# One hybrid block: gated LRU and pooling mixer, FFN, embedding gate

A Trainium2 kernel in Tile, and a series of changes to it. Each change is traced through the code, then its result is given.

The kernel runs one layer on transposed activations, in [P, T] tiles of 128 channels by 1024 tokens. Every operand of the weight products is split, by `hi` and `lo` or by `split_scaled`, into a rounded float32r part and its remainder, and `mm3` or `mm6` sums three products of these parts in PSUM banks. Large products go through `strassen`, seven products per pair of output blocks, whose operand sums, S2 apart, are built in place over halves of their source tiles. `drive` walks `units` and for each one runs the previous post, loads weights, issues their `second` and `first` parts, calls pre, steps the `background` generators and then emits the matmuls. Most working tiles share tag "a" with NA = 51 slots; Tile orders the engines by the accesses as the code writes them, so the order of the Python calls decides which value each read sees.

## The kernel

This version passes the check below.

~~~python
from collections import deque
from contextlib import ExitStack
import concourse.bass as bass
import concourse.tile as tile
from concourse import mybir
from concourse._compat import with_exitstack
F32 = mybir.dt.float32
BF16 = mybir.dt.bfloat16
F32R = mybir.dt.float32r
AF = mybir.ActivationFunctionType
ALU = mybir.AluOpType
ET = mybir.EngineType
P = 128
D = 1024
T = 1024
H = 512
KD = D // P
DFF = 2816
NJ = DFF // P
PLE = 256
KP = PLE // P
NG = 4
NH = 8
EPS = 1e-6
LRU_C = 8.0
NA = 51
NWARM = 10
NFIRST = 4
NHOLD = 4
CHUNKS = ((0, 3), (3, 7), (7, 11))
AHEAD = 3
LOADS = 2
RATE = 0.5
C_G1, C_BG, C_PS, C_CW, C_CB, C_BR, C_BI, C_LAM, C_G2, C_G3, C_GF = (
    0, 8, 24, 28, 60, 68, 76, 84, 92, 100, 108)
NCONST = 116
PRODUCT = {1: ("A11", "B11", "A"), 2: ("A12", "B21", "B"), 3: ("S4", "B22", "C"),
           4: ("A22", "T4", "A"), 5: ("S1", "T1", "C"), 6: ("S2", "T2", "A"), 7: ("S3", "T3", "A")}
class Unit:
    def __init__(self, wops, emit, post=None, pre=None, us=2.7):
        self.wops, self.emit, self.post, self.pre, self.us = wops, emit, post, pre, us
        self.ahead, self.loads = AHEAD, LOADS
        self.early = None
@with_exitstack
def hybrid_block(ctx: ExitStack, tc: tile.TileContext, xT, pT, vec, w_in, w_rgig, w_pool,
                 w_pproj, w_lru, w_out, w_fin, w_fout, w_pg, w_pp, outT):
    nc = tc.nc
    act, dve, pool, pe = nc.scalar, nc.vector, nc.gpsimd, nc.tensor
    cp = ctx.enter_context(tc.tile_pool(name="cp", bufs=1))
    ap_ = ctx.enter_context(tc.tile_pool(name="ap", bufs=1))
    dp = ctx.enter_context(tc.tile_pool(name="dp", bufs=1, space=bass.MemoryType.DRAM))
    pp = ctx.enter_context(tc.tile_pool(name="pp", bufs=8, space=bass.MemoryType.PSUM))
    ctx.enter_context(tc.manual_schedule(engines={ET.PE, ET.SP, ET.DVE, ET.Activation, ET.Pool}))
    def at(name, dt=F32):
        return ap_.tile([P, T], dt, name=name, tag="a", bufs=NA)
    def ps():
        return pp.tile([P, H], F32, name="ps", tag="ps")
    def spill(name):
        return dp.tile([P, T], F32, name=name, tag=name)
    LOW, HIGH = slice(0, H), slice(H, T)
    def store(out, x):
        pool.dma_start(out, x)
    warm = cp.tile([P, H], BF16, name="warm")
    dve.memset(warm, 1.0)
    wps = ps()
    for _ in range(NWARM):
        pe.matmul(wps, warm[:, :P], warm, start=True, stop=True)
    cv = cp.tile([P, NCONST], F32, name="cv")
    mean = cp.tile([P, 1], F32, name="mean")
    pool.memset(mean, 1.0 / D)
    ident = cp.tile([P, P], F32, name="ident")
    pool.memset(ident, 1.0)
    pool.affine_select(ident, ident, pattern=[[-1, P]], compare_op=ALU.is_equal, fill=0.0, base=0,
                       channel_multiplier=1)
    icnt = cp.tile([P, 16], F32, name="icnt")
    for t in range(16):
        pool.memset(icnt[:, t:t + 1], 1.0 / (t + 1))
    def col(base, i):
        return cv[:, base + i:base + i + 1]
    def hi(op, x):
        act.copy(op[:, :x.shape[1]], x)
    def lo(op, x):
        n = x.shape[1]
        dve.tensor_tensor(op[:, H:H + n], x, op[:, :n].bitcast(F32), ALU.subtract)
    def split(x, name):
        ops = at(name, F32R), at(name, F32R)
        for op, s in zip(ops, (LOW, HIGH)):
            hi(op, x[:, s])
        for op, s in zip(ops, (LOW, HIGH)):
            lo(op, x[:, s])
        return ops
    def split_scaled(x, scale, name):
        ops = at(name, F32R), at(name, F32R)
        for op, s in zip(ops, (LOW, HIGH)):
            act.activation(op[:, :H], x[:, s], AF.Copy, scale=scale)
        for op, s in zip(ops, (LOW, HIGH)):
            dve.scalar_tensor_tensor(op[:, H:], x[:, s], scale, op[:, :H].bitcast(F32), ALU.mult,
                                     ALU.subtract)
        return ops
    class Raw:
        def __init__(self, src):
            self.src, self.tile = src, None
        def load(self):
            if self.tile is None:
                n = self.src.shape[-1]
                self.tile = at("wr")
                nc.sync.dma_start(self.tile[:, :n], self.src)
    class Direct:
        def __init__(self, raw, a, b):
            self.raw, self.a, self.b = raw, a, b
        def load(self):
            self.raw.load()
        def first(self):
            self.x = self.raw.tile[:, self.a:self.b]
            self.op = at("w", F32R)
            hi(self.op, self.x)
        def second(self):
            lo(self.op, self.x)
            del self.x
    class PairOf:
        def __init__(self, src1, src2, shared, j):
            self.r1, self.r2 = Raw(src1), Raw(src2)
            self.shared, self.j = shared, j
            self.n = src1.shape[-1] // 2
        def place(self, name):
            n = self.n
            if name == "S2":
                t = self.shared[self.j // 2]
                return t[:, :n] if self.j % 2 == 0 else t[:, H:H + n]
            r, right = {"A11": (self.r1, 0), "S3": (self.r1, 0), "A12": (self.r1, 1), "S4": (self.r1, 1),
                        "A21": (self.r2, 0), "S1": (self.r2, 0), "A22": (self.r2, 1)}[name]
            return r.tile[:, right * n:(right + 1) * n]
        def operand(self, name):
            if name == "S2" and self.j // 2 not in self.shared:
                self.shared[self.j // 2] = at("s2")
            for f, out, a, b in {"S1": ((dve.tensor_sub, "S3", "A11", "A21"),
                                        (dve.tensor_add, "S1", "A21", "A22")),
                                 "S2": ((dve.tensor_sub, "S2", "A22", "S3"),),
                                 "S4": ((dve.tensor_sub, "S4", "A12", "S2"),)}.get(name, ()):
                f(self.place(out), self.place(a), self.place(b))
            return at("w", F32R), self.place(name)
    class Sum:
        def __init__(self, pair, name):
            self.pair, self.name = pair, name
        def load(self):
            if self.name in ("A11", "A12"):
                self.pair.r1.load()
            else:
                self.pair.r2.load()
        def first(self):
            self.op, self.x = self.pair.operand(self.name)
            hi(self.op, self.x)
        def second(self):
            lo(self.op, self.x)
            del self.x
    def mm3(bank, wop, c, xop, first, last, more=False):
        a, b = wop[:, c * P:(c + 1) * P], wop[:, H + c * P:H + (c + 1) * P]
        pe.matmul(bank, a, xop[:, :H], start=first, stop=False, skip_group_check=more)
        pe.matmul(bank, a, xop[:, H:], start=False, stop=False, skip_group_check=more)
        pe.matmul(bank, b, xop[:, :H], start=False, stop=last, skip_group_check=more)
    def mm6(banks, wop, c, xops, first, last):
        a, b = wop[:, c * P:(c + 1) * P], wop[:, H + c * P:H + (c + 1) * P]
        for w, s, f, e in ((a, LOW, first, False), (a, HIGH, False, False), (b, LOW, False, last)):
            for bank, xop in zip(banks, xops):
                pe.matmul(bank, w, xop[:, s], start=f, stop=e)
    background = deque()
    have = set()
    credit = [0.0]
    def step(g):
        try:
            return next(g)
        except StopIteration:
            background.remove(g)
            return 0.0
    def run_background(us):
        credit[0] = min(credit[0] + us, 3.0)
        waiting = []
        while credit[0] > 0:
            g = next((g for g in list(background)[:2] if g not in waiting), None)
            if g is None:
                return
            cost = step(g)
            if cost is None:
                waiting.append(g)
            else:
                credit[0] -= cost
                if g in background and len(background) > 1 and background[0] is g:
                    background[0], background[1] = background[1], background[0]
    def force(*keys):
        while any(k not in have for k in keys):
            assert background or inserted, keys
            for g in list(background)[:2]:
                step(g)
            while inserted:
                u = inserted.popleft()
                u.emit()
                u.post()
    def finish(g):
        for _ in g:
            pass
    units = []
    inserted = deque()
    def drive():
        wseq, place = [], {}
        for u in units:
            for w in u.wops:
                if id(w) not in place:
                    place[id(w)] = len(wseq)
                    wseq.append(w)
        loaded = made = done = 0
        at_w = -1
        before = None
        def after():
            if before is not None and before.post is not None:
                before.post()
        for u in units:
            while inserted:
                after()
                before = inserted.popleft()
                before.emit()
            after()
            before = u
            if u.early is not None:
                u.early()
            for w in u.wops:
                at_w = max(at_w, place[id(w)])
            last = min(at_w + u.ahead, len(wseq) - 1)
            while loaded < len(wseq) and loaded <= last + 1 + u.loads:
                wseq[loaded].load()
                loaded += 1
            while done < made and done <= last:
                wseq[done].second()
                done += 1
            while made < len(wseq) and made <= last + 1:
                wseq[made].first()
                made += 1
            while done <= at_w:
                wseq[done].second()
                done += 1
            if u.pre is not None:
                u.pre()
            run_background(u.us * RATE)
            u.emit()
        after()
    def add_square(x, ss, first):
        if first:
            act.activation(ss, x, AF.Square)
        else:
            sq = at("sq")
            act.activation(sq, x, AF.Square)
            dve.tensor_add(ss, ss, sq)
    class Rstd:
        def __init__(self, ss, t0=0, t1=T):
            self.ss, self.t0, self.t1, self.n = ss, t0, t1, (t1 - t0) // P
        def sums(self, last=None):
            n = self.n
            m = ps()
            for i in range(n):
                t = self.t0 + i * P
                pe.matmul(m[:, i:i + 1], self.ss[:, t:t + P], mean, start=True, stop=last is None)
                if last is not None:
                    pe.matmul(m[:, i:i + 1], last[:, i * P:(i + 1) * P], mean, start=False, stop=True)
            sm = cp.tile([P, 3, 8], F32, name="sm", tag="sm", bufs=3)
            v, r, t = (sm[:, i, :n] for i in range(3))
            dve.tensor_scalar(v, m[:, :n], EPS, None, ALU.add)
            act.activation(t, v, AF.Sqrt)
            dve.reciprocal(r, t)
            dve.tensor_mul(t, r, r)
            dve.tensor_mul(t, t, v)
            dve.tensor_scalar(t, t, -0.5, 1.5, ALU.mult, ALU.add)
            dve.tensor_mul(r, r, t)
            self.v, self.r = v, r
        def spread(self, r=None, keep=True):
            r = self.r if r is None else r
            rep = at("rstd") if keep else None
            for b in range(0, self.n, 4):
                bank = ps()
                n = min(4, self.n - b)
                for i in range(n):
                    pe.matmul(bank[:, i * P:(i + 1) * P],
                              r[:, b + i:b + i + 1].broadcast_to([P, P]), ident, start=True, stop=True)
                if not keep:
                    return bank
                act.copy(rep[:, self.t0 + b * P:self.t0 + (b + n) * P], bank[:, :n * P])
            return rep
    class Acts:
        def __init__(self, nk=4):
            self.op, self.a, self.b, self.done, self.nk = {}, {}, {}, set(), nk
            self.steps = [(n, k, s) for n in ORDER for k, s in
                          [(0, 0)] + [p for k in range(1, nk) for p in ((k, 0), (k - 1, 1))] + [(nk - 1, 1)]]
        def source(self, name, k):
            t = (self.b if name in ("B21", "B22") else self.a)[k]
            return t[:, HIGH if name in ("B22", "T3") else LOW]
        def run(self, name, k, second):
            if (name, k, second) in self.done:
                return
            self.done.add((name, k, second))
            x = self.source(name, k)
            if second:
                lo(self.op[name, k], x)
                return
            a = self.a[k]
            if name == "T1":
                dve.tensor_sub(x, a[:, HIGH], x)
            elif name == "T2":
                b = self.b[k]
                dve.tensor_sub(x, b[:, HIGH], x)
                dve.tensor_sub(a[:, HIGH], b[:, HIGH], a[:, HIGH])
            elif name == "T4":
                dve.tensor_sub(x, self.b[k][:, LOW], x)
            self.op[name, k] = at("x" + name, F32R)
            hi(self.op[name, k], x)
        def make(self, name, part=1.0):
            mine = [s for s in self.steps if s[0] == name]
            for s in mine[:-int(-len(mine) * part // 1)]:
                self.run(*s)
    ORDER = ("B11", "T1", "T2", "B21", "T3", "B22", "T4")
    QS = (1, 5, 6, 2, 7, 3, 4)
    def strassen(acts, pairs, out_of, pre=None, nk=4, last=None, groups=None):
        ws = []
        banks = {}
        outs = {}
        n = len(pairs)
        groups = groups or [3] + [2] * ((n - 6) // 2) + [3]
        for size in groups:
            shared = {}
            ws += [PairOf(*p, shared, j) for j, p in enumerate(pairs[len(ws):len(ws) + size])]
        def unit(i, q, where, j, size):
            wname, xname, bname = PRODUCT[q]
            w = Sum(ws[i], wname)
            def emit():
                if (i, bname) not in banks:
                    banks[i, bname] = ps()
                bank = banks[i, bname]
                first = q in (1, 2, 5)
                for k in range(nk):
                    mm3(bank, w.op, k, acts.op[xname, k], first and k == 0, k == nk - 1,
                        not first)
            def post():
                if i not in outs:
                    outs[i] = out_of(i)
                outs[i](q, banks[i, bname])
            u = Unit([w], emit, post, us=0.68 * nk)
            if pre is not None and where == 0:
                u.pre = lambda: pre(q, j, size)
            elif last is not None and where == len(groups) - 1:
                u.pre = lambda: last(q, j, size)
            return u
        i = 0
        for where, size in enumerate(groups):
            units.extend(unit(i + j, q, where, j, size) for q in QS for j in range(size))
            i += size
    def some_operands(acts, k, names):
        for name in names:
            if name == "T2":
                acts.run("T1", k, 0)
                acts.run("T1", k, 1)
            acts.run(name, k, 0)
            yield {"T1": 0.7, "T2": 1.4, "T4": 0.7}.get(name, 0.1)
            yield None
            acts.run(name, k, 1)
            yield 0.7
    def prepare(acts):
        def pre(q, j, size):
            at_q = QS.index(q)
            if j == 0:
                acts.make(ORDER[at_q])
            if at_q + 1 < len(ORDER):
                acts.make(ORDER[at_q + 1], part=(j + 1) / size)
        return pre
    class Plain:
        def __init__(self, then1, then2):
            self.then = then1, then2
            self.z, self.left = None, {2, 3}
        def __call__(self, q, bank):
            if self.z is None:
                self.z = at("z"), at("z")
            self.left.discard(q)
            z1, z2 = self.z
            if q == 1:
                act.copy(z1[:, LOW], bank)
            elif q == 2:
                dve.tensor_add(z1[:, LOW], z1[:, LOW], bank)
            elif q == 6:
                act.copy(z1[:, HIGH], bank)
            elif q == 3:
                dve.tensor_add(z1[:, HIGH], z1[:, HIGH], bank)
            elif q == 5:
                act.copy(z2[:, HIGH], bank)
            elif q == 7:
                dve.tensor_add(z2[:, HIGH], z2[:, HIGH], bank)
            else:
                act.copy(z2[:, LOW], bank)
                self.then[1](z2)
            if q in (2, 3) and not self.left:
                self.then[0](z1)
    ps_raw = [at("pr") for _ in range(KP)]
    xk = [at("x") for _ in range(KD)]
    wpp_ops = [Direct(Raw(w_pp[m]), 0, PLE) for m in range(KD)]
    act.dma_start(cv, vec)
    for k in range(KD):
        nc.sync.dma_start(xk[k], xT[k])
    for k in range(KP):
        nc.sync.dma_start(ps_raw[k], pT[k])
        wpp_ops[k].load()
    for k in range(KP, KD):
        wpp_ops[k].load()
    ss1 = at("ss")
    for k in range(KD):
        add_square(xk[k], ss1, k == 0)
    pops = [(at("p", F32R), at("p", F32R)) for _ in ps_raw]
    for k in range(KP):
        for i in (0, 1):
            for f in (hi, lo):
                f(pops[k][i], ps_raw[k][:, (LOW, HIGH)[i]])
        wpp_ops[k].first()
        wpp_ops[k].second()
    for w in wpp_ops[KP:]:
        w.first()
        w.second()
    e_spill = [spill(f"e{m}") for m in range(KD)]
    norm1 = Rstd(ss1)
    state = {}
    def ple_unit(m):
        banks = []
        w = wpp_ops[m]
        def emit():
            if m == 0:
                norm1.sums()
            banks.extend((ps(), ps()))
            for k in range(KP):
                if k == 1 and m == 2:
                    state["rstd1"] = norm1.spread()
                for bank, xop in zip(banks, pops[k]):
                    mm3(bank, w.op, k, xop, k == 0, k == KP - 1)
        def post():
            e = at("e")
            act.copy(e[:, LOW], banks[0])
            act.copy(e[:, HIGH], banks[1])
            store(e_spill[m], e)
        u = Unit([], emit, post)
        if m < 2:
            u.ahead, u.loads = -2, 6
        else:
            u.ahead = min(2 * m - 4, AHEAD)
        return u
    beside = [ple_unit(m) for m in range(NFIRST, KD)]
    for m in range(NFIRST):
        units.append(ple_unit(m))
    xa = Acts()
    def normed(x, g):
        dve.scalar_tensor_tensor(x, x, g, state["rstd1"], ALU.mult, ALU.mult)
    prepare_x = prepare(xa)
    def pre_z(q, j, size):
        if q == 1 and j:
            for k in (2 * j - 2, 2 * j - 1):
                normed(xk[4 + k], col(C_G1, 4 + k))
                xa.b[k] = xk[4 + k]
        prepare_x(q, j, size)
        if q == 4:
            have.add("xa")
    sc = cp.tile([P, 8, NH], F32, name="sc")
    e_, d_, s_, s2, acc, mx, nsp, psp = (sc[:, i, :] for i in range(8))
    def softplus():
        while "xa" not in have:
            yield None
        lam = cv[:, C_LAM:C_LAM + NH]
        act.activation(e_, lam, AF.Abs)
        act.activation(e_, e_, AF.Exp, scale=-1.0)
        pool.tensor_scalar(d_, e_, 2.0, None, ALU.add)
        yield None
        dve.reciprocal(d_, d_)
        pool.tensor_mul(s_, e_, d_)
        pool.tensor_mul(s2, s_, s_)
        pool.tensor_scalar(acc, s2, 1.0 / 17, 1.0 / 15, ALU.mult, ALU.add)
        for q in (13, 11, 9, 7, 5, 3, 1):
            pool.tensor_mul(acc, acc, s2)
            pool.tensor_scalar(acc, acc, 1.0 / q, None, ALU.add)
        pool.tensor_mul(acc, acc, s_)
        pool.tensor_scalar(mx, lam, -1.0, 0.0, ALU.mult, ALU.max)
        pool.tensor_add(acc, acc, acc)
        pool.tensor_add(acc, acc, mx)
        pool.tensor_scalar(nsp, acc, -LRU_C, None, ALU.mult)
        pool.tensor_scalar(psp, acc, LRU_C, None, ALU.mult)
        yield 0.4
    def kept_operands(a, b, out, k, key):
        acts = Acts(1)
        acts.a[0], acts.b[0] = a, b
        for name in ORDER:
            acts.run(name, 0, 0)
            yield {"T1": 0.7, "T2": 1.4, "T4": 0.7}.get(name, 0.1)
            yield None
            acts.run(name, 0, 1)
            store(out[name, k], acts.op.pop((name, 0)).bitcast(F32))
            yield 0.7
        have.add((key, k))
    class Loaded:
        def __init__(self, src, key, k0, n, order, begin, step):
            self.src, self.key, self.k0, self.op = src, key, k0, {}
            self.order, self.begin, self.step, self.units = order, begin, step, 0
        def load_some(self, every=False):
            n = len(self.order) if every else int((self.units - self.begin) / self.step) + 1
            self.units += 1
            for name, k in self.order[len(self.op):max(n, 0)]:
                force((self.key, self.k0 + k))
                self.op[name, k] = at("l" + name, F32R)
                nc.sync.dma_start(self.op[name, k].bitcast(F32), self.src[name, self.k0 + k])
    gl_spill = [spill(f"gl{c}") for c in range(NH)]
    y_spill = [spill(f"y{c}") for c in range(NH)]
    g_spill = [spill(f"g{i}") for i in range(16)]
    m_spill = [spill(f"mx{i}") for i in range(NG)]
    def chain(c, z):
        while "xa" not in have:
            yield None
        if c % 2:
            for _ in range(5):
                yield None
        xc = at("xc")
        act.activation(xc, z, AF.Identity, scale=col(C_CW, 3 * NH + c), bias=col(C_CB, c))
        yield None
        for j in (2, 1, 0):
            d = 3 - j
            dve.scalar_tensor_tensor(xc[:, d:], z[:, :T - d], col(C_CW, j * NH + c), xc[:, d:],
                                     ALU.mult, ALU.add)
            if j == 2:
                wr = at("wrg")[:, :2 * P]
                nc.sync.dma_start(wr, w_rgig[c])
            yield 1.3
        w = at("wrgo", F32R)
        xo = {0: at("xc0", F32R)}
        hi(w, wr)
        hi(xo[0], xc[:, LOW])
        yield None
        lo(w, wr)
        lo(xo[0], xc[:, LOW])
        yield 1.1
        r, ig = at("r"), at("ig")
        def half(h):
            banks = []
            def emit():
                banks.extend((ps(), ps()))
                for i in (0, 1):
                    mm3(banks[i], w, i, xo[h], True, True)
            def post():
                s = (LOW, HIGH)[h]
                act.activation(r[:, s], banks[0], AF.Sigmoid, bias=col(C_BR, c))
                act.activation(ig[:, s], banks[1], AF.Sigmoid, bias=col(C_BI, c))
                have.add(("rg", c, h))
            return Unit([], emit, post)
        yield None
        inserted.append(half(0))
        xo[1] = at("xc1", F32R)
        hi(xo[1], xc[:, HIGH])
        yield None
        lo(xo[1], xc[:, HIGH])
        yield 0.7
        yield None
        inserted.append(half(1))
        while ("rg", c, 1) not in have:
            yield None
        th, q = at("th"), at("q")
        act.activation(th, r, AF.Tanh, scale=psp[:, c:c + 1])
        act.activation(r, r, AF.Exp, scale=nsp[:, c:c + 1])
        act.activation(q, r, AF.Square)
        dve.tensor_mul(ig, ig, xc)
        yield 1.2
        yield None
        dve.scalar_tensor_tensor(th, q, 1.0, th, ALU.add, ALU.mult)
        dve.tensor_scalar(th, th, 0.0, None, ALU.max)
        yield 1.9
        act.activation(th, th, AF.Sqrt)
        pool.memset(th[:, 0:1], 1.0)
        while ("gl", c) not in have:
            yield None
        gl = at("gl")
        nc.sync.dma_start(gl, gl_spill[c])
        yield None
        dve.tensor_mul(ig, ig, th)
        yield 1.2
        dve.tensor_tensor_scan(ig, r, ig, 0.0, ALU.mult, ALU.add)
        yield 2.3
        dve.tensor_mul(ig, ig, gl)
        yield 1.2
        store(y_spill[c], ig)
        have.add(("y", c))
    wpo = {}
    def pooling(gi, z):
        while "xa" not in have:
            yield None
        w = 2 << gi
        cur = z
        for i in range(gi + 1):
            d = 1 << i
            nxt = at("ws")
            pool.tensor_copy(nxt[:, :d], cur[:, :d])
            dve.tensor_add(nxt[:, d:], cur[:, d:], cur[:, :T - d])
            cur = nxt
            yield 1.3
        wr = at("wrp")[:, :P]
        nc.sync.dma_start(wr, w_pool[:, gi * P:(gi + 1) * P])
        dve.tensor_mul(cur[:, :w], cur[:, :w], icnt[:, :w])
        dve.tensor_sub(cur[:, :w], cur[:, :w], z[:, :w])
        dve.scalar_tensor_tensor(cur[:, w:], cur[:, w:], 1.0 / w, z[:, w:], ALU.mult, ALU.subtract)
        yield 1.6
        wo = at("wpo", F32R)
        xo = {0: at("pl0", F32R)}
        hi(wo, wr)
        hi(xo[0], cur[:, LOW])
        yield None
        lo(wo, wr)
        lo(xo[0], cur[:, LOW])
        yield 0.9
        mx_ = at("mx")
        def half(h):
            bank = []
            def emit():
                bank.append(ps())
                mm3(bank[0], wo, 0, xo[h], True, True)
            def post():
                act.activation(mx_[:, (LOW, HIGH)[h]], bank[0], AF.Copy, scale=col(C_PS, gi))
                if h == 1:
                    store(m_spill[gi], mx_)
                    have.add(("mx", gi))
            return Unit([], emit, post)
        yield None
        inserted.append(half(0))
        xo[1] = at("pl1", F32R)
        hi(xo[1], cur[:, HIGH])
        yield None
        lo(xo[1], cur[:, HIGH])
        yield 0.7
        yield None
        inserted.append(half(1))
        yield 0.1
    ZP, ZL, ZG, ZS = 0, 4, 12, 20
    def then(i):
        def lru(z):
            background.append(chain(i - ZL, z))
            if i == ZL + NH - 1:
                background.append(begin_mixed())
        def pool_(z):
            background.append(pooling(i, z))
        def gelu(z):
            act.activation(z, z, AF.Gelu_apprx_tanh)
            store(gl_spill[i - ZG], z)
            have.add(("gl", i - ZG))
        def gate(z):
            act.activation(z, z, AF.Sigmoid, bias=col(C_BG, i - ZS))
            store(g_spill[i - ZS], z)
        return gate if i >= ZS else gelu if i >= ZG else lru if i >= ZL else pool_
    zs = []
    rest = [(ZS + i, ZS + i + 1) for i in range(0, 16, 2)]
    rest[1:1] = [(ZP, ZP + 1)]
    rest[3:3] = [(ZP + 2, ZP + 3)]
    for c in range(0, NH, 2):
        zs += [(ZL + c, ZL + c + 1), (ZG + c, ZG + c + 1)] + rest[:2]
        rest = rest[2:]
    zs += rest
    background.append(softplus())
    def last_z(q, j, size):
        if q == 6:
            have.add("free")
    strassen(xa, [(w_in[a], w_in[b]) for a, b in zs],
             lambda i: Plain(then(zs[i][0]), then(zs[i][1])), pre_z, last=last_z)
    def early():
        for k in range(4):
            normed(xk[k], col(C_G1, k))
            xa.a[k] = xk[k]
            xa.run("B11", k, 0)
            if k:
                xa.run("B11", k - 1, 1)
        xa.run("B11", 3, 1)
    units[NFIRST].early = early
    for i, u in enumerate(beside):
        units.insert(NFIRST + 1 + 2 * i, u)
    def plain(srcs, nk, xs_of, done, pre=None, side=1, order=None):
        order = order or range(nk)
        mine = {}
        for m, src in enumerate(srcs):
            raws = Raw(src)
            banks = {}
            parts = [(a, min(a + 4, nk)) for a in range(0, nk, 4)]
            for a, b in parts:
                w = Direct(raws, a * P, b * P)
                def emit(m=m, w=w, a=a, b=b, banks=banks):
                    if a == 0:
                        banks[m] = ps(), ps()
                    xs = xs_of()
                    for k in order[a:b]:
                        mm6(banks[m], w.op, k % 4, xs[k], k == order[0], k == order[-1])
                def post(m=m, b=b, banks=banks):
                    if b == nk:
                        done(m, banks[m])
                def before(m=m, a=a):
                    if pre is not None:
                        pre(m, a)
                mine[m, a] = Unit([w], emit, post, before, us=1.36 * (b - a))
        seq = [(m, a) for a, b in parts for m in range(side)]
        seq += [(m, a) for m in range(side, len(srcs)) for a, b in parts]
        units.extend(mine[i] for i in seq)
    mixed, ys = {}, {}
    t0 = {}
    gate_of = {}
    def load_gate(i):
        gate_of[i] = at("g")
        nc.sync.dma_start(gate_of[i], g_spill[i])
    def reload(src, into, key, name):
        x = at(name)
        nc.sync.dma_start(x, src)
        yield None
        yield None
        ops = into[key] = at(name, F32R), at(name, F32R)
        hi(ops[0], x[:, LOW])
        hi(ops[1], x[:, HIGH])
        yield None
        lo(ops[0], x[:, LOW])
        lo(ops[1], x[:, HIGH])
        have.add((name, "op", key))
        yield 1.4
    def begin_mixed():
        while "free" not in have or any(("mx", g) not in have for g in range(NG)):
            yield None
        for gi in range(NG):
            background.append(reload(m_spill[gi], mixed, gi, "mx"))
        load_gate(0)
    def pre_pproj(m, a):
        if m == 0:
            force(*[("y", c) for c in range(NH)], *[("mx", "op", g) for g in range(NG)])
            for c in range(NH):
                background.append(reload(y_spill[c], ys, c, "y"))
        if m + 1 < KD:
            load_gate(m + 1)
    def done_pproj(m, banks):
        g = gate_of.pop(m)
        for b, s in zip(banks, (LOW, HIGH)):
            dve.tensor_mul(g[:, s], g[:, s], b)
        t0[m] = g
    plain([w_pproj[m] for m in range(KD)], NG, lambda: mixed, done_pproj, pre_pproj)
    ms = {}
    def pre_lru(m, a):
        if m == 0 and a == 0:
            force(*[("y", "op", c) for c in range(4)])
            load_gate(8)
        if m == 0 and a == 4:
            force(*[("y", "op", c) for c in range(4, NH)])
        if a == 0 and m + 1 < KD:
            load_gate(8 + m + 1)
    def done_lru(m, banks):
        g = gate_of.pop(8 + m)
        for b, s in zip(banks, (LOW, HIGH)):
            dve.tensor_mul(g[:, s], g[:, s], b)
        dve.tensor_add(g, g, t0.pop(m))
        ms[m] = split(g, "m")
    plain([w_lru[m] for m in range(KD)], KD, lambda: ys, done_lru, pre_lru, 2)
    h_spill = [spill(f"h{m}") for m in range(KD)]
    va = Acts()
    xr = {}
    def load_xr(m):
        xr[m] = at("xr")
        nc.sync.dma_start(xr[m], xT[m])
    def pre_out(m, a):
        if a == 0:
            if m == 0:
                state["ss2"] = at("ss")
                state["rep1"] = norm1.spread()
                load_xr(0)
            if m + 1 < KD:
                load_xr(m + 1)
    def residual(m):
        def then(z):
            h = xr.pop(m)
            for b, s in zip(z, (LOW, HIGH)):
                dve.tensor_add(h[:, s], h[:, s], b)
            store(h_spill[m], h)
            v = at("v")
            dve.scalar_tensor_tensor(v, h, col(C_G2, m), state["rep1"], ALU.mult, ALU.mult)
            if m % 2 == 0:
                va.a[m // 2] = v
                background.append(some_operands(va, m // 2, ("B11", "T1")))
            else:
                va.b[m // 2] = v
                background.append(some_operands(va, m // 2, ("T2",)))
            add_square(h, state["ss2"], m == 0)
            if m == KD - 1:
                state["norm2"] = Rstd(state["ss2"])
        return then
    plain([w_out[m] for m in range(KD)], KD, lambda: ms, lambda m, banks: residual(m)(banks), pre_out, 2)
    f_spill = [spill(f"f{j}") for j in range(NJ)]
    prepare_v = prepare(va)
    def pre_fin(q, j, size):
        prepare_v(q, j, size)
        if q == 5 and j == 0:
            state["norm2"].sums()
            n2 = state["norm2"]
            ratio = cp.tile([P, 8], F32, name="ratio")
            dve.reciprocal(ratio, norm1.r)
            dve.tensor_mul(ratio, ratio, n2.r)
            state["ratio"] = ratio
        if q == 7 and j == 0:
            state["rep2"] = state["norm2"].spread(state["ratio"])
        if q == 4:
            have.add("va")
    class Gated:
        def __init__(self, j):
            self.j, self.g, self.u, self.left = j, None, None, 7
        def __call__(self, q, bank):
            if self.g is None:
                self.g, self.u = at("fg"), at("fu")
            g, u = self.g, self.u
            if q == 1:
                act.copy(g[:, LOW], bank)
            elif q == 2:
                dve.tensor_add(g[:, LOW], g[:, LOW], bank)
            elif q == 6:
                act.copy(g[:, HIGH], bank)
            elif q == 3:
                dve.tensor_add(g[:, HIGH], g[:, HIGH], bank)
            elif q == 5:
                act.copy(u[:, HIGH], bank)
            elif q == 7:
                dve.tensor_add(u[:, HIGH], u[:, HIGH], bank)
            else:
                dve.tensor_mul(u[:, LOW], bank, state["rep2"][:, LOW])
            self.left -= 1
            if not self.left:
                background.append(self.last())
        def last(self):
            while "va" not in have:
                yield None
            rep, g, u = state["rep2"], self.g, self.u
            dve.tensor_mul(g, g, rep)
            act.activation(g, g, AF.Silu)
            dve.tensor_mul(u[:, HIGH], u[:, HIGH], rep[:, HIGH])
            yield 1.9
            yield None
            dve.tensor_mul(u, u, g)
            f_tile[self.j] = u
            yield 1.2
            if self.j % 2:
                k = self.j // 2
                background.append(kept_operands(f_tile.pop(2 * k), f_tile.pop(2 * k + 1), f_spill, k, "f"))
    f_tile = {}
    f_spill = {(n, k): dp.tile([P, T], F32, name=f"f{n}_{k}", tag=f"f{n}_{k}")
               for n in ORDER for k in range(NJ // 2)}
    hs, v2 = {}, {}
    class Residual:
        def __init__(self, c, i):
            self.c, self.i, self.left = c, i, [4, 3]
            if c == 0:
                for m in (2 * i, 2 * i + 1):
                    hs[m] = at("h")
            elif c == 1:
                self.h = at("hr"), at("hr")
                for m, h in zip((2 * i, 2 * i + 1), self.h):
                    nc.sync.dma_start(h, h_spill[m])
        def __call__(self, q, bank):
            h = hs[2 * self.i], hs[2 * self.i + 1]
            for t, s in {1: ((0, LOW),), 2: ((0, LOW),), 6: ((0, HIGH),), 3: ((0, HIGH),),
                         5: ((1, HIGH),), 7: ((1, HIGH),), 4: ((1, LOW),)}[q]:
                if self.c == 0 and q in (1, 5, 6, 4):
                    act.copy(h[t][:, s], bank)
                else:
                    dve.tensor_add(h[t][:, s], h[t][:, s], bank)
                self.left[t] -= 1
                if not self.left[t] and self.c == 1:
                    dve.tensor_add(h[t], h[t], self.h[t])
                if not self.left[t] and self.c == len(CHUNKS) - 1:
                    complete.append(2 * self.i + t)
                    if "room" in have:
                        some_v2()
    complete = deque()
    def some_v2():
        while complete:
            done_fout(complete.popleft())
    def done_fout(m):
        if "ss3" not in state:
            state["ss3"] = at("ss")
            first = True
        else:
            first = False
        v2[m] = split_scaled(hs[m], col(C_G3, m), "v2")
        add_square(hs[m], state["ss3"], first)
    chunks = [Loaded(f_spill, "f", k0, k1 - k0, [(n, k) for n in ORDER for k in range(k1 - k0)],
                     4 if k0 == 0 else 3, 1.1 if k0 == 0 else 0.8) for k0, k1 in CHUNKS]
    def next_chunk(c):
        def last(q, j, size):
            if c < len(CHUNKS):
                chunks[c].load_some()
                return
            if q == QS[3]:
                have.add("room")
            if "room" in have and complete:
                done_fout(complete.popleft())
        return last
    strassen(va, [(w_fin[j], w_fin[NJ + j]) for j in range(NJ)], Gated, pre_fin,
             last=next_chunk(0))
    for c, (k0, k1) in enumerate(CHUNKS):
        def pre_fout(q, j, size, c=c):
            chunks[c].load_some()
        strassen(chunks[c], [(w_fout[2 * i, :, k0 * 2 * P:k1 * 2 * P],
                              w_fout[2 * i + 1, :, k0 * 2 * P:k1 * 2 * P]) for i in range(KD // 2)],
                 lambda i, c=c: Residual(c, i), pre_fout, k1 - k0, next_chunk(c + 1), [2, 2])
    def run_all():
        while background:
            for g in list(background)[:2]:
                step(g)
    es = {}
    def load_e(m):
        es[m] = at("e")
        nc.sync.dma_start(es[m], e_spill[m])
    def ple_gate(m, s, bank, ss, last=False):
        hm = hs[m][:, s]
        g = state["gp"] = at("pg")
        g = g[:, :H]
        dve.tensor_mul(g, bank, state["rstd3"][:, s])
        act.activation(g, g, AF.Sigmoid)
        some()
        dve.tensor_mul(g, g, es[m][:, s])
        dve.tensor_add(hm, hm, g)
        if m == 0:
            act.activation(ss[:, s], hm, AF.Square)
        else:
            sq = at("sq")[:, :H]
            act.activation(sq, hm, AF.Square)
            some()
            if last:
                return sq
            dve.tensor_add(ss[:, s], ss[:, s], sq)
    def put_out(rstd4, m, s):
        hm = hs[m][:, s]
        dve.scalar_tensor_tensor(hm, hm, col(C_GF, m), rstd4, ALU.mult, ALU.mult)
        nc.sync.dma_start(outT[m, :, s], hm)
    todo = deque()
    def some():
        if todo:
            put_out(*todo.popleft())
    def pre_pg(m, a):
        if m == 0 and a == 0:
            run_all()
            state["ss4"] = at("ss4")
            load_e(0)
            load_e(1)
        elif a == 0 and m + 1 < KD:
            load_e(m + 1)
        if m == 0 and a == 4:
            state["norm3"] = Rstd(state["ss3"])
            state["norm3"].sums()
    def done_pg(m, banks):
        if "rstd3" not in state:
            state["rstd3"] = state["norm3"].spread()
        for b, s in zip(banks, (LOW, HIGH)):
            ple_gate(m, s, b, state["ss4"])
    plain([w_pg[m] for m in range(KD - NHOLD)], KD, lambda: v2, done_pg, pre_pg, 3,
          (0, 1, 2, 3, 4, 6, 5, 7))
    tails = {}
    for m in range(KD - NHOLD, KD):
        r = Raw(w_pg[m])
        tails[m] = Direct(r, 0, H), Direct(r, H, T)
    halves = {}
    for p, s in enumerate((LOW, HIGH)):
        for m in range(KD - NHOLD, KD):
            bank = []
            def emit(p=p, m=m, bank=bank):
                bank.append(ps())
                for k in range(KD):
                    if p == 1 and m == KD - NHOLD and k == 5:
                        halves[0] = Rstd(state["ss4"], 0, H)
                        halves[0].sums()
                    mm3(bank[0], tails[m][k // 4].op, k % 4, v2[k][p], k == 0, k == KD - 1)
                if p == 1 and m == KD - NHOLD:
                    rep = halves[0].spread(keep=False)
                    todo.extend((rep, i, LOW) for i in range(KD))
            def post(p=p, m=m, s=s, bank=bank):
                end = p == 1 and m == KD - 1
                sq = ple_gate(m, s, bank[0], state["ss4"], end)
                if not end:
                    some()
                    return
                while todo:
                    some()
                n4 = Rstd(state["ss4"], H, T)
                n4.sums(sq)
                rep = n4.spread(keep=False)
                for i in range(KD):
                    put_out(rep, i, HIGH)
            def pre(p=p, m=m):
                if p == 0 and m + 1 < KD:
                    load_e(m + 1)
            units.append(Unit(list(tails[m]), emit, post, pre, us=5.4))
    drive()
def kernel(**inputs):
    import numpy as np
    import concourse.bacc as bacc
    from concourse.bass_utils import run_bass_kernel_spmd
    a = {k: np.asarray(v) for k, v in inputs.items()}
    def cols(v):
        return v.reshape(-1, P).T
    def tiles(w):
        k, m = w.shape
        return np.ascontiguousarray(
            w.reshape(k // P, P, m // P, P).transpose(2, 1, 0, 3)).reshape(m // P, P, k)
    vec = np.concatenate([
        cols(a["norm1_g"][0]), cols(a["b_gate"][0].reshape(-1)), cols(a["pool_scale"][0]),
        cols(a["conv_w"][0].reshape(-1)), cols(a["conv_b"][0]), cols(a["b_rg"][0].reshape(-1)),
        cols(a["b_ig"][0].reshape(-1)), cols(a["lru_lambda"][0]), cols(a["norm2_g"][0]),
        cols(a["ple_norm_g"][0]), cols(a["final_g"])], axis=1)
    def pairs(w):
        return w.reshape(KD // 2, 2, P, -1).transpose(1, 0, 2, 3).reshape(D, -1)
    blocks = [2 * k + i for k0, k1 in CHUNKS for i in (0, 1) for k in range(k0, k1)]
    arrays = {
        "xT": a["x"][0].T.reshape(KD, P, T),
        "pT": a["p"][0, 0].T.reshape(KP, P, T),
        "vec": vec,
        "w_in": tiles(a["w_in"][0]),
        "w_rgig": np.concatenate([a["w_rg"][0], a["w_ig"][0]], axis=2),
        "w_pool": a["pool_w"][0].transpose(1, 0, 2).reshape(P, NG * P),
        "w_pproj": tiles(a["pool_proj"][0]),
        "w_lru": tiles(a["lru_proj"][0]),
        "w_out": tiles(a["w_out"][0]),
        "w_fin": tiles(pairs(a["w_ffn_in"][0])),
        "w_fout": tiles(a["w_ffn_out"][0].reshape(NJ, P, D)[blocks].reshape(DFF, D)),
        "w_pg": tiles(a["w_ple_gate"][0]),
        "w_pp": tiles(a["w_ple_proj"][0]),
    }
    arrays = {k: np.ascontiguousarray(v) for k, v in arrays.items()}
    nc = bacc.Bacc("TRN2", target_bir_lowering=False, num_devices=1)
    args = [nc.dram_tensor(k, v.shape, F32, kind="ExternalInput").ap() for k, v in arrays.items()]
    args.append(nc.dram_tensor("outT", (KD, P, T), F32, kind="ExternalOutput").ap())
    with tile.TileContext(nc) as tc:
        hybrid_block(tc, *args)
    r = run_bass_kernel_spmd(nc, [arrays], core_ids=[0])
    got = np.asarray(r.results[0]["outT"])
    return np.ascontiguousarray(got.reshape(D, T).T).reshape(1, T, D)
~~~

## The check

Each version is built for the chip and then run in the instruction-level simulator with its race detector on. The run must end, and the outputs must be finite and agree with the reference within bounds. A version can fail by a data race (a PSUM bank conflict among them), a semaphore race, a deadlock, NaN or inf, wrong values, a read of memory that it has not written, or a refusal by the build. The simulator fills memory that was never written with NaN and refuses most reads of bytes that still belong to an earlier tile. Tile gives a tile its slot at its first write; tiles of one tag take their slots in the order in which the code first writes them, while other ready work may be reordered; a deadlock over slots is found when the kernel is built.

## Change 1, to the kernel above

~~~diff
--- before.py
+++ after.py
@@ -736,7 +736,7 @@
             dve.tensor_mul(g[:, s], g[:, s], b)
         t0[m] = g
     plain([w_pproj[m] for m in range(KD)], NG, lambda: mixed, done_pproj, pre_pproj)
-    ms = {}
+    ma = Acts()
     def pre_lru(m, a):
         if m == 0 and a == 0:
             force(*[("y", "op", c) for c in range(4)])
@@ -750,7 +750,12 @@
         for b, s in zip(banks, (LOW, HIGH)):
             dve.tensor_mul(g[:, s], g[:, s], b)
         dve.tensor_add(g, g, t0.pop(m))
-        ms[m] = split(g, "m")
+        if m % 2 == 0:
+            ma.a[m // 2] = g
+            background.append(some_operands(ma, m // 2, ("B11", "T1")))
+        else:
+            ma.b[m // 2] = g
+            background.append(some_operands(ma, m // 2, ("T2", "B21")))
     plain([w_lru[m] for m in range(KD)], KD, lambda: ys, done_lru, pre_lru, 2)
     h_spill = [spill(f"h{m}") for m in range(KD)]
     va = Acts()
@@ -758,14 +763,18 @@
     def load_xr(m):
         xr[m] = at("xr")
         nc.sync.dma_start(xr[m], xT[m])
-    def pre_out(m, a):
-        if a == 0:
-            if m == 0:
-                state["ss2"] = at("ss")
-                state["rep1"] = norm1.spread()
-                load_xr(0)
-            if m + 1 < KD:
-                load_xr(m + 1)
+    prepare_m = prepare(ma)
+    def loads_of_group(m0):
+        def pre(q, j, size):
+            i = QS.index(q)
+            if m0 == 0:
+                if i == 0 and j == 0:
+                    state["ss2"] = at("ss")
+                    state["rep1"] = norm1.spread()
+                prepare_m(q, j, size)
+            if j == 0 and i in (2, 3, 4, 5):
+                load_xr(m0 + {2: 0, 3: 2, 4: 1, 5: 3}[i])
+        return pre
     def residual(m):
         def then(z):
             h = xr.pop(m)
@@ -784,7 +793,9 @@
             if m == KD - 1:
                 state["norm2"] = Rstd(state["ss2"])
         return then
-    plain([w_out[m] for m in range(KD)], KD, lambda: ms, lambda m, banks: residual(m)(banks), pre_out, 2)
+    strassen(ma, [(w_out[2 * i], w_out[2 * i + 1]) for i in range(KD // 2)],
+             lambda i: Plain(residual(2 * i), residual(2 * i + 1)), loads_of_group(0),
+             last=loads_of_group(4), groups=[2, 2])
     f_spill = [spill(f"f{j}") for j in range(NJ)]
     prepare_v = prepare(va)
     def pre_fin(q, j, size):
@@ -1016,7 +1027,7 @@
         "w_pool": a["pool_w"][0].transpose(1, 0, 2).reshape(P, NG * P),
         "w_pproj": tiles(a["pool_proj"][0]),
         "w_lru": tiles(a["lru_proj"][0]),
-        "w_out": tiles(a["w_out"][0]),
+        "w_out": tiles(pairs(a["w_out"][0])),
         "w_fin": tiles(pairs(a["w_ffn_in"][0])),
         "w_fout": tiles(a["w_ffn_out"][0].reshape(NJ, P, D)[blocks].reshape(DFF, D)),
         "w_pg": tiles(a["w_ple_gate"][0]),
~~~

The change computes the w_out product with strassen, feeding it from ma through some_operands and prepare_m, routing results through Plain to residual, and reordering w_out with pairs. Two things are to be checked: whether each b that residual's zip takes from z is the [P, H] half matching its slice of h, and whether each half of ma.a and ma.b is fully read before T1 or T2 overwrites it.

`strassen` hands each product to `Plain`, which owns `self.z = at("z"), at("z")`, two [P, T] tiles of 128 by 1024. Products follow `QS`, so `self.left` is emptied at q = 3, and `self.then[0](z1)` passes one whole tile to `then` of `residual(0)`. That body still runs `for b, s in zip(z, (LOW, HIGH))`, which suited the pair of [P, H] banks that the removed `plain` call passed. Iterating z1 steps its first dimension, so the first b is one row, a view whose leading dimension is 1024 long. `dve.tensor_add(h[:, s], h[:, s], b)` then takes 128 partitions from h and 1024 from b.

For the halves of ma, `some_operands` issues hi and lo of B11 before T1 rewrites a's LOW half. The generator with T2 is appended at least one unit later, behind the first in `background`, when the first's next step is B11's lo or a later one, and the `done` set admits each step once. That place holds, but the add on b has no legal shape, so the build refuses it at the first z1 handed over.

Verdict: the build refuses it.

Result: the version was refused by the build.

~~~text
AssertionError: tensor_tensor partition size mismatch: AP[0] has 128 partitions, AP[2] has 1024 partitions
  line 215, in after: before.post()
  line 342, in post: outs[i](q, banks[i, bname])
  line 396, in __call__: self.then[0](z1)
  line 782, in then: dve.tensor_add(h[:, s], h[:, s], b)
~~~

## Change 2, to the kernel above

~~~diff
--- before.py
+++ after.py
@@ -452,6 +452,13 @@
         dve.scalar_tensor_tensor(x, x, g, state["rstd1"], ALU.mult, ALU.mult)
     prepare_x = prepare(xa)
     def pre_z(q, j, size):
+        if q == 1 and j == 0:
+            for k in range(4):
+                normed(xk[k], col(C_G1, k))
+                xa.a[k] = xk[k]
+                xa.run("B11", k, 0)
+                if k:
+                    xa.run("B11", k - 1, 1)
         if q == 1 and j:
             for k in (2 * j - 2, 2 * j - 1):
                 normed(xk[4 + k], col(C_G1, 4 + k))
@@ -662,17 +669,6 @@
             have.add("free")
     strassen(xa, [(w_in[a], w_in[b]) for a, b in zs],
              lambda i: Plain(then(zs[i][0]), then(zs[i][1])), pre_z, last=last_z)
-    def early():
-        for k in range(4):
-            normed(xk[k], col(C_G1, k))
-            xa.a[k] = xk[k]
-            xa.run("B11", k, 0)
-            if k:
-                xa.run("B11", k - 1, 1)
-        xa.run("B11", 3, 1)
-    units[NFIRST].early = early
-    for i, u in enumerate(beside):
-        units.insert(NFIRST + 1 + 2 * i, u)
     def plain(srcs, nk, xs_of, done, pre=None, side=1, order=None):
         order = order or range(nk)
         mine = {}
~~~

The change moves the normalisation and B11 operands of xk[0] to xk[3] from early into the first pre_z call, and removes early and the loop inserting the beside units. Two things are to be checked: whether state["rstd1"] and the B11 operands are written before the first product reads them, and whether every e_spill[m] that load_e reads has been written.

`units` begins with `ple_unit(0)` to `ple_unit(3)`. `ple_unit(0)` emits `norm1.sums()`, and `ple_unit(2)` sets `state["rstd1"]` at k == 1, before the first product's pre calls `pre_z` with q == 1 and j == 0. The new lines issue hi of all four B11 operands and lo of k = 0, 1 and 2. The lo of k = 3 comes from `prepare_x`, because `acts.make(ORDER[at_q])` walks all 8 steps of B11. `drive` calls u.pre before u.emit, so this place holds.

Each e_spill[m] has one writer, `store(e_spill[m], e)` in the post of `ple_unit(m)`. Units 4 to 7 are built into `beside`, and the removed loop was what put them into `units`. `drive` takes units only from `units` and `inserted`, so e_spill[4] to e_spill[7] are never written.

`pre_pg` with m == 3 and a == 0 calls `load_e(4)`, and `nc.sync.dma_start(es[m], e_spill[m])` reads a whole unwritten tile. The simulator holds NaN there.

Verdict: it produces NaN or inf.

Result: the version produced NaN or inf.

~~~text
NonfiniteError: e4_204 has 131072 nan elements, 100%
~~~

## Change 3, to the kernel above

~~~diff
--- before.py
+++ after.py
@@ -717,6 +717,15 @@
         lo(ops[1], x[:, HIGH])
         have.add((name, "op", key))
         yield 1.4
+    ya = Acts()
+    def reload_pair(k):
+        t = at("y"), at("y")
+        for i in (0, 1):
+            nc.sync.dma_start(t[i], y_spill[2 * k + i])
+        yield None
+        yield None
+        ya.a[k], ya.b[k] = t
+        yield from some_operands(ya, k, ORDER[:5])
     def begin_mixed():
         while "free" not in have or any(("mx", g) not in have for g in range(NG)):
             yield None
@@ -726,32 +735,44 @@
     def pre_pproj(m, a):
         if m == 0:
             force(*[("y", c) for c in range(NH)], *[("mx", "op", g) for g in range(NG)])
-            for c in range(NH):
-                background.append(reload(y_spill[c], ys, c, "y"))
+            for k in range(NH // 2):
+                background.append(reload_pair(k))
         if m + 1 < KD:
             load_gate(m + 1)
     def done_pproj(m, banks):
         g = gate_of.pop(m)
         for b, s in zip(banks, (LOW, HIGH)):
             dve.tensor_mul(g[:, s], g[:, s], b)
-        t0[m] = g
+        store(t_spill[m], g)
+    t_spill = [spill(f"t{m}") for m in range(KD)]
     plain([w_pproj[m] for m in range(KD)], NG, lambda: mixed, done_pproj, pre_pproj)
     ms = {}
-    def pre_lru(m, a):
-        if m == 0 and a == 0:
-            force(*[("y", "op", c) for c in range(4)])
-            load_gate(8)
-        if m == 0 and a == 4:
-            force(*[("y", "op", c) for c in range(4, NH)])
-        if a == 0 and m + 1 < KD:
-            load_gate(8 + m + 1)
-    def done_lru(m, banks):
-        g = gate_of.pop(8 + m)
-        for b, s in zip(banks, (LOW, HIGH)):
-            dve.tensor_mul(g[:, s], g[:, s], b)
-        dve.tensor_add(g, g, t0.pop(m))
-        ms[m] = split(g, "m")
-    plain([w_lru[m] for m in range(KD)], KD, lambda: ys, done_lru, pre_lru, 2)
+    prepare_y = prepare(ya)
+    def gates_of_group(m0):
+        def pre(q, j, size):
+            i = QS.index(q)
+            if m0 == 0:
+                if i == 0 and j == 0:
+                    while len(ya.b) < NH // 2:
+                        for g in list(background)[:2]:
+                            step(g)
+                prepare_y(q, j, size)
+            if j == 0 and i in (2, 3, 4, 5):
+                m = m0 + {2: 0, 3: 2, 4: 1, 5: 3}[i]
+                load_gate(8 + m)
+                t0[m] = at("t")
+                nc.sync.dma_start(t0[m], t_spill[m])
+        return pre
+    def merge(m):
+        def then(z):
+            g = gate_of.pop(8 + m)
+            dve.tensor_mul(g, g, z)
+            dve.tensor_add(g, g, t0.pop(m))
+            ms[m] = split(g, "m")
+        return then
+    strassen(ya, [(w_lru[2 * i], w_lru[2 * i + 1]) for i in range(KD // 2)],
+             lambda i: Plain(merge(2 * i), merge(2 * i + 1)), gates_of_group(0),
+             last=gates_of_group(4), groups=[2, 2])
     h_spill = [spill(f"h{m}") for m in range(KD)]
     va = Acts()
     xr = {}
@@ -784,7 +805,8 @@
             if m == KD - 1:
                 state["norm2"] = Rstd(state["ss2"])
         return then
-    plain([w_out[m] for m in range(KD)], KD, lambda: ms, lambda m, banks: residual(m)(banks), pre_out, 2)
+    plain([w_out[m] for m in range(KD)], KD, lambda: ms, lambda m, banks: residual(m)(banks), pre_out, 2,
+          (0, 1, 2, 3, 4, 6, 5, 7))
     f_spill = [spill(f"f{j}") for j in range(NJ)]
     prepare_v = prepare(va)
     def pre_fin(q, j, size):
@@ -1015,7 +1037,7 @@
         "w_rgig": np.concatenate([a["w_rg"][0], a["w_ig"][0]], axis=2),
         "w_pool": a["pool_w"][0].transpose(1, 0, 2).reshape(P, NG * P),
         "w_pproj": tiles(a["pool_proj"][0]),
-        "w_lru": tiles(a["lru_proj"][0]),
+        "w_lru": tiles(pairs(a["lru_proj"][0])),
         "w_out": tiles(a["w_out"][0]),
         "w_fin": tiles(pairs(a["w_ffn_in"][0])),
         "w_fout": tiles(a["w_ffn_out"][0].reshape(NJ, P, D)[blocks].reshape(DFF, D)),
~~~

The change computes the w_lru product with strassen on ya, passes the w_pproj results through t_spill, and reorders the w_out contraction. Two things are to be checked: whether each half of ya.a and ya.b is read by its operand's hi and lo before T1, T2 or T4 overwrites it, and whether the tag "a" tiles live during this product fit in NA slots.

For one k, `reload_pair` runs `some_operands(ya, k, ORDER[:5])`, which issues hi and lo of a name before the next name starts. B11's lo reads a's LOW half before T1 rewrites it, and T1's lo precedes T2, which rewrites both halves of a. `prepare_y` keeps that order through `make` and `done`: T2 is complete at q = 6, and T4 begins at q = 3, three products later. No operand writes b. `pairs` puts even row blocks left and odd ones right, as ya.a and ya.b hold them.

In code order the slots are fullest in the first group's pre at q = 3, j = 0. Both groups need the 24 operands made so far, and half of T4 adds 3 while releasing b[0..2] and a[0], which leaves 4 y tiles. With 4 z, 4 gates, 4 reloaded t0, 5 weight operands and 3 raw weights, 27 + 4 + 4 + 4 + 4 + 5 + 3 = 51 = NA. The next unit falls to 49 by `merge(0)`, returns to 51 with one raw and one weight operand, and drops as T4 ends.

Verdict: it passes the check.

Result: the version passed the check.

## Change 4, on top of change 3

~~~diff
--- before.py
+++ after.py
@@ -743,8 +743,7 @@
         g = gate_of.pop(m)
         for b, s in zip(banks, (LOW, HIGH)):
             dve.tensor_mul(g[:, s], g[:, s], b)
-        store(t_spill[m], g)
-    t_spill = [spill(f"t{m}") for m in range(KD)]
+        t0[m] = g
     plain([w_pproj[m] for m in range(KD)], NG, lambda: mixed, done_pproj, pre_pproj)
     ms = {}
     prepare_y = prepare(ya)
@@ -758,10 +757,7 @@
                             step(g)
                 prepare_y(q, j, size)
             if j == 0 and i in (2, 3, 4, 5):
-                m = m0 + {2: 0, 3: 2, 4: 1, 5: 3}[i]
-                load_gate(8 + m)
-                t0[m] = at("t")
-                nc.sync.dma_start(t0[m], t_spill[m])
+                load_gate(8 + m0 + {2: 0, 3: 2, 4: 1, 5: 3}[i])
         return pre
     def merge(m):
         def then(z):
~~~

The change drops t_spill and its reload, so done_pproj leaves each gated tile in t0 until merge pops it. Two things are to be checked: whether every t0[m] is written before merge(m) adds it, and whether the eight t0 tiles, held beside the ya operands and w_lru weights, leave enough of the NA slots for each later first write to proceed.

The eight w_pproj units stand before the strassen units in `units`, and `done_pproj(m)` is the post of unit m. It multiplies g by both banks and then sets `t0[m] = g`; the last post goes out in `after()` of the first strassen unit. `merge(0)` comes only after q = 3, so every t0[m] is written before it is added.

Take the load in `drive` for unit q = 7, j = 1, which reaches the first raw weight of pair 3. With everything runnable done, the slots hold 8 t0, 3 gates, 8 y, 20 operands of B11, T1, T2, B21 and T3, 3 of B22, 4 z, 3 weight operands for q = 3 and q = 4, one raw of pair 1 and one of pair 2. That is 51 of 51.

The t0, gates and z wait for q = 3 or a later product, and q = 3 needs the fourth B22, first written after this load. The y tiles wait for T4, the operands for the second group, the weight operands for q = 3 and q = 4, and both raws for later `at("w")` writes. All of these stand behind the load, so the circle closes.

Verdict: it deadlocks.

Result: the version deadlocked.

~~~text
DeadlockException: Deadlock detected!
Tile wr_4132 (needed by I-4133, InstDMACopy from kernel.py::107) is waiting for a slot of tag 'a' of pool 'ap' (bufs=51); all of that tag's slots are held by g_3237, g_3597, g_3640, g_3675, g_3714, g_3757, g_3802, g_3837, g_4026, g_4067, g_4117, w_4063, w_4085, w_4108, wr_3797, wr_4105, xB11_3677, xB11_3679, xB11_3927, xB11_3929, xB21_3841, xB21_3843, xB21_4024, xB21_4044, xB22_4110, xB22_4112, xB22_4115, xT1_3719, xT1_3722, xT1_3934, xT1_3957, xT2_3763, xT2_3767, xT2_3982, xT2_4003, xT3_3880, xT3_3882, xT3_4065, xT3_4087, y_3599, y_3600, y_3603, y_3604, y_3919, y_3920, y_3923, y_3924, z_3949, [cut]
If the tiles on a line above must be live at the same time, raise bufs= for their tag or give some of them another tag.
  line 1047, in kernel: with tile.TileContext(nc) as tc:
~~~

## Change 5, to the kernel above

This one passes the check and is taken as given; a later change starts from it.

~~~diff
--- before.py
+++ after.py
@@ -25,7 +25,7 @@
 LRU_C = 8.0
 NA = 51
 NWARM = 10
-NFIRST = 4
+NFIRST = 3
 NHOLD = 4
 CHUNKS = ((0, 3), (3, 7), (7, 11))
 AHEAD = 3
@@ -232,6 +232,9 @@
                 wseq[done].second()
                 done += 1
             while made < len(wseq) and made <= last + 1:
+                if made - done >= 2:
+                    wseq[done].second()
+                    done += 1
                 wseq[made].first()
                 made += 1
             while done <= at_w:
@@ -429,7 +432,7 @@
                 norm1.sums()
             banks.extend((ps(), ps()))
             for k in range(KP):
-                if k == 1 and m == 2:
+                if k == 1 and m == 1:
                     state["rstd1"] = norm1.spread()
                 for bank, xop in zip(banks, pops[k]):
                     mm3(bank, w.op, k, xop, k == 0, k == KP - 1)
@@ -439,10 +442,10 @@
             act.copy(e[:, HIGH], banks[1])
             store(e_spill[m], e)
         u = Unit([], emit, post)
-        if m < 2:
+        if m < 3:
             u.ahead, u.loads = -2, 6
         else:
-            u.ahead = min(2 * m - 4, AHEAD)
+            u.ahead = min(2 * m - 6, AHEAD)
         return u
     beside = [ple_unit(m) for m in range(NFIRST, KD)]
     for m in range(NFIRST):
@@ -670,10 +673,10 @@
             if k:
                 xa.run("B11", k - 1, 1)
         xa.run("B11", 3, 1)
-    units[NFIRST].early = early
+    beside[0].early = early
     for i, u in enumerate(beside):
-        units.insert(NFIRST + 1 + 2 * i, u)
-    def plain(srcs, nk, xs_of, done, pre=None, side=1, order=None):
+        units.insert(NFIRST + (0, 2, 4, 6, 8)[i], u)
+    def plain(srcs, nk, xs_of, done, pre=None, side=1, order=None, ahead=AHEAD):
         order = order or range(nk)
         mine = {}
         for m, src in enumerate(srcs):
@@ -697,6 +700,8 @@
                 mine[m, a] = Unit([w], emit, post, before, us=1.36 * (b - a))
         seq = [(m, a) for a, b in parts for m in range(side)]
         seq += [(m, a) for m in range(side, len(srcs)) for a, b in parts]
+        for u in mine.values():
+            u.ahead = ahead
         units.extend(mine[i] for i in seq)
     mixed, ys = {}, {}
     t0 = {}
@@ -736,7 +741,7 @@
             dve.tensor_mul(g[:, s], g[:, s], b)
         t0[m] = g
     plain([w_pproj[m] for m in range(KD)], NG, lambda: mixed, done_pproj, pre_pproj)
-    ms = {}
+    ma = Acts()
     def pre_lru(m, a):
         if m == 0 and a == 0:
             force(*[("y", "op", c) for c in range(4)])
@@ -750,7 +755,12 @@
         for b, s in zip(banks, (LOW, HIGH)):
             dve.tensor_mul(g[:, s], g[:, s], b)
         dve.tensor_add(g, g, t0.pop(m))
-        ms[m] = split(g, "m")
+        if m % 2 == 0:
+            ma.a[m // 2] = g
+            background.append(some_operands(ma, m // 2, ("B11", "T1")))
+        else:
+            ma.b[m // 2] = g
+            background.append(some_operands(ma, m // 2, ("T2", "B21")))
     plain([w_lru[m] for m in range(KD)], KD, lambda: ys, done_lru, pre_lru, 2)
     h_spill = [spill(f"h{m}") for m in range(KD)]
     va = Acts()
@@ -758,19 +768,22 @@
     def load_xr(m):
         xr[m] = at("xr")
         nc.sync.dma_start(xr[m], xT[m])
-    def pre_out(m, a):
-        if a == 0:
-            if m == 0:
-                state["ss2"] = at("ss")
-                state["rep1"] = norm1.spread()
-                load_xr(0)
-            if m + 1 < KD:
-                load_xr(m + 1)
+    prepare_m = prepare(ma)
+    def loads_of_group(m0):
+        def pre(q, j, size):
+            i = QS.index(q)
+            if m0 == 0:
+                if i == 0 and j == 0:
+                    state["ss2"] = at("ss")
+                    state["rep1"] = norm1.spread()
+                prepare_m(q, j, size)
+            if j == 0 and i in (2, 3, 4, 5):
+                load_xr(m0 + {2: 0, 3: 2, 4: 1, 5: 3}[i])
+        return pre
     def residual(m):
         def then(z):
             h = xr.pop(m)
-            for b, s in zip(z, (LOW, HIGH)):
-                dve.tensor_add(h[:, s], h[:, s], b)
+            dve.tensor_add(h, h, z)
             store(h_spill[m], h)
             v = at("v")
             dve.scalar_tensor_tensor(v, h, col(C_G2, m), state["rep1"], ALU.mult, ALU.mult)
@@ -784,7 +797,9 @@
             if m == KD - 1:
                 state["norm2"] = Rstd(state["ss2"])
         return then
-    plain([w_out[m] for m in range(KD)], KD, lambda: ms, lambda m, banks: residual(m)(banks), pre_out, 2)
+    strassen(ma, [(w_out[2 * i], w_out[2 * i + 1]) for i in range(KD // 2)],
+             lambda i: Plain(residual(2 * i), residual(2 * i + 1)), loads_of_group(0),
+             last=loads_of_group(4), groups=[2, 2])
     f_spill = [spill(f"f{j}") for j in range(NJ)]
     prepare_v = prepare(va)
     def pre_fin(q, j, size):
@@ -951,7 +966,7 @@
         for b, s in zip(banks, (LOW, HIGH)):
             ple_gate(m, s, b, state["ss4"])
     plain([w_pg[m] for m in range(KD - NHOLD)], KD, lambda: v2, done_pg, pre_pg, 3,
-          (0, 1, 2, 3, 4, 6, 5, 7))
+          (0, 1, 2, 3, 4, 6, 5, 7), 8)
     tails = {}
     for m in range(KD - NHOLD, KD):
         r = Raw(w_pg[m])
@@ -986,7 +1001,9 @@
             def pre(p=p, m=m):
                 if p == 0 and m + 1 < KD:
                     load_e(m + 1)
-            units.append(Unit(list(tails[m]), emit, post, pre, us=5.4))
+            u = Unit(list(tails[m]), emit, post, pre, us=5.4)
+            u.ahead = 8
+            units.append(u)
     drive()
 def kernel(**inputs):
     import numpy as np
@@ -1016,7 +1033,7 @@
         "w_pool": a["pool_w"][0].transpose(1, 0, 2).reshape(P, NG * P),
         "w_pproj": tiles(a["pool_proj"][0]),
         "w_lru": tiles(a["lru_proj"][0]),
-        "w_out": tiles(a["w_out"][0]),
+        "w_out": tiles(pairs(a["w_out"][0])),
         "w_fin": tiles(pairs(a["w_ffn_in"][0])),
         "w_fout": tiles(a["w_ffn_out"][0].reshape(NJ, P, D)[blocks].reshape(DFF, D)),
         "w_pg": tiles(a["w_ple_gate"][0]),
~~~

## Change 6, to the kernel above

~~~diff
--- before.py
+++ after.py
@@ -25,7 +25,7 @@
 LRU_C = 8.0
 NA = 51
 NWARM = 10
-NFIRST = 4
+NFIRST = 3
 NHOLD = 4
 CHUNKS = ((0, 3), (3, 7), (7, 11))
 AHEAD = 3
~~~

The change lowers NFIRST from 4 to 3, so ple_unit(3) joins beside and the first strassen unit follows ple_unit(2). Two things are to be checked: whether state["rstd1"] is set before early reads it, and whether drive runs second on each A11 operand before the first of S1 writes S3 into that A11's place.

`units` now begins with `ple_unit(0)`, `ple_unit(1)` and `ple_unit(2)`, and `units[NFIRST].early = early` marks units[3], the first product. `ple_unit(2)` sets `state["rstd1"]` in its emit, and `drive` calls u.early in the following iteration, so the first place holds.

Indices 0 to 2 of wseq are A11 of pairs 0 to 2, and indices 3 to 5 are S1 of the same pairs. Units 0 and 1 have ahead -2 and make nothing. Unit 2 has ahead 0, so last is -1 and only the first of index 0 goes out. At the first product at_w is 0 and last is 3: the loop of seconds stops at `made`, which is 1, so only index 0 gets its second. The loop of firsts then runs indices 1, 2, 3 and 4.

Index 4 is S1 of pair 1, and its `dve.tensor_sub` writes S3 over A11 of pair 1. Index 1's second comes one unit later, so its `lo` subtracts hi of A11 from S3. Product 1 of that pair is computed from a wrong remainder, and its output is wrong.

Verdict: it gives wrong values.

Result: the version gave wrong values.

~~~text
output 0 (1, 1024, 1024): relative error 4.214e-01 (under 2e-2 is asked for); farthest at (0, 432, 986): -4.946200370788574 for 2.2873001098632812
~~~

## Change 7, on top of change 5

~~~diff
--- before.py
+++ after.py
@@ -432,7 +432,7 @@
                 norm1.sums()
             banks.extend((ps(), ps()))
             for k in range(KP):
-                if k == 1 and m == 1:
+                if k == 1 and m == 2:
                     state["rstd1"] = norm1.spread()
                 for bank, xop in zip(banks, pops[k]):
                     mm3(bank, w.op, k, xop, k == 0, k == KP - 1)
@@ -442,10 +442,10 @@
             act.copy(e[:, HIGH], banks[1])
             store(e_spill[m], e)
         u = Unit([], emit, post)
-        if m < 3:
+        if m < 2:
             u.ahead, u.loads = -2, 6
         else:
-            u.ahead = min(2 * m - 6, AHEAD)
+            u.ahead = min(2 * m - 4, AHEAD)
         return u
     beside = [ple_unit(m) for m in range(NFIRST, KD)]
     for m in range(NFIRST):
~~~

The change moves the rstd1 spread from ple_unit(1) to ple_unit(2), limits the ahead of -2 to the first two units, and gives later ple units a larger ahead. Two things are to be checked: whether state["rstd1"] is set before early on beside[0] reads it, and whether each A11 operand's second precedes the S1 first that overwrites A11's place.

`units` reads `ple_unit(0)`, `ple_unit(1)`, `ple_unit(2)`, then `beside[0]`, which is `ple_unit(3)` since NFIRST is 3, and then the first product. `norm1.sums()` is in the emit of `ple_unit(0)`, and `norm1.spread()` now sits in the emit of `ple_unit(2)` at k == 1. `drive` emits that unit before it reaches `beside[0]` and calls u.early there, so `normed` finds `state["rstd1"]` set and its tile written earlier in code order.

Indices 0 to 2 are A11 of pairs 0 to 2, and 3 to 5 are S1. `ple_unit(2)` has ahead 0, so last is -1 and the first of index 0 goes out. `ple_unit(3)` has ahead 2, so last is 1: index 0 gets its second, then indices 1 and 2 their firsts. At the first product last is 3, so the seconds of indices 1 and 2 go out before the firsts of 3 and 4. S3 therefore reaches A11's place in pairs 0 and 1 after both remainders were taken, and pair 2's S1, index 5, comes later still.

Verdict: it passes the check.

Result: the version passed the check.

## Change 8, on top of change 7

~~~diff
--- before.py
+++ after.py
@@ -25,7 +25,7 @@
 LRU_C = 8.0
 NA = 51
 NWARM = 10
-NFIRST = 3
+NFIRST = 4
 NHOLD = 4
 CHUNKS = ((0, 3), (3, 7), (7, 11))
 AHEAD = 3
@@ -232,9 +232,6 @@
                 wseq[done].second()
                 done += 1
             while made < len(wseq) and made <= last + 1:
-                if made - done >= 2:
-                    wseq[done].second()
-                    done += 1
                 wseq[made].first()
                 made += 1
             while done <= at_w:
@@ -673,10 +670,10 @@
             if k:
                 xa.run("B11", k - 1, 1)
         xa.run("B11", 3, 1)
-    beside[0].early = early
+    units[NFIRST].early = early
     for i, u in enumerate(beside):
-        units.insert(NFIRST + (0, 2, 4, 6, 8)[i], u)
-    def plain(srcs, nk, xs_of, done, pre=None, side=1, order=None, ahead=AHEAD):
+        units.insert(NFIRST + 1 + 2 * i, u)
+    def plain(srcs, nk, xs_of, done, pre=None, side=1, order=None):
         order = order or range(nk)
         mine = {}
         for m, src in enumerate(srcs):
@@ -700,8 +697,6 @@
                 mine[m, a] = Unit([w], emit, post, before, us=1.36 * (b - a))
         seq = [(m, a) for a, b in parts for m in range(side)]
         seq += [(m, a) for m in range(side, len(srcs)) for a, b in parts]
-        for u in mine.values():
-            u.ahead = ahead
         units.extend(mine[i] for i in seq)
     mixed, ys = {}, {}
     t0 = {}
@@ -966,7 +961,7 @@
         for b, s in zip(banks, (LOW, HIGH)):
             ple_gate(m, s, b, state["ss4"])
     plain([w_pg[m] for m in range(KD - NHOLD)], KD, lambda: v2, done_pg, pre_pg, 3,
-          (0, 1, 2, 3, 4, 6, 5, 7), 8)
+          (0, 1, 2, 3, 4, 6, 5, 7))
     tails = {}
     for m in range(KD - NHOLD, KD):
         r = Raw(w_pg[m])
@@ -1001,9 +996,7 @@
             def pre(p=p, m=m):
                 if p == 0 and m + 1 < KD:
                     load_e(m + 1)
-            u = Unit(list(tails[m]), emit, post, pre, us=5.4)
-            u.ahead = 8
-            units.append(u)
+            units.append(Unit(list(tails[m]), emit, post, pre, us=5.4))
     drive()
 def kernel(**inputs):
     import numpy as np
@@ -1033,7 +1026,7 @@
         "w_pool": a["pool_w"][0].transpose(1, 0, 2).reshape(P, NG * P),
         "w_pproj": tiles(a["pool_proj"][0]),
         "w_lru": tiles(a["lru_proj"][0]),
-        "w_out": tiles(pairs(a["w_out"][0])),
+        "w_out": tiles(a["w_out"][0]),
         "w_fin": tiles(pairs(a["w_ffn_in"][0])),
         "w_fout": tiles(a["w_ffn_out"][0].reshape(NJ, P, D)[blocks].reshape(DFF, D)),
         "w_pg": tiles(a["w_ple_gate"][0]),
~~~

The change restores NFIRST = 4, the earlier drive loop, beside placement and default ahead, and passes w_out through tiles without pairs, keeping its strassen call. Two things are to be checked: whether each A11 operand's second runs before S1's first overwrites its place, and whether w_out's row order in each weight half matches the blocks in ma.a and ma.b.

With NFIRST = 4, `ple_unit(2)` has ahead 0 and issues the first of index 0. `ple_unit(3)` has ahead 2 and issues second 0, first 1 and first 2. At the first product last is 3, so seconds 1 and 2 precede firsts 3 and 4, which are S1 of pairs 0 and 1. Afterwards each unit that brings one new weight operand runs seconds to at_w + 3 before the first of at_w + 4, and S1 trails its A11 by at least 2 indices. This place holds.

`done_lru` stores block m in `ma.a[m // 2]` when m is even and in `ma.b[m // 2]` when it is odd, so ma.a holds blocks 0, 2, 4, 6 and ma.b holds 1, 3, 5, 7. `PairOf.place` takes A11 and A21 from the left 512 columns of a w_out tile and A12 and A22 from the right. `tiles(a["w_out"][0])` lays row blocks in order, so the left half carries rows 0, 1, 2, 3 and the right half 4, 5, 6, 7.

Chunk k of the left half, rows k, meets activation 2k, and rows 4 + k meet 2k + 1. They agree only at blocks 0 and 7; six of eight contraction blocks are mismatched, and h is wrong.

Verdict: it gives wrong values.

Result: the version gave wrong values.

~~~text
output 0 (1, 1024, 1024): relative error 1.298e+00 (under 2e-2 is asked for); farthest at (0, 598, 797): -9.369088172912598 for 9.749695777893066
~~~
